# A change to a kernel

A Trainium2 kernel in raw Bass. Each change is traced through the code before it is run; then its result is given, and at the end why.

## The inputs

From the reference program:

~~~python
D_MODEL = 1024
BATCH = 1
SEQ = 512
DEPTH = 2
N_EVEN = (DEPTH + 1) // 2
N_ODD = DEPTH // 2
F32 = jnp.float32
NORM_EPS = 1e-6
D_FF = 2816
CONV_WIDTH = 4
LRU_WIDTH = D_MODEL // 2
LRU_BLOCKS = 8
LRU_BLOCK = LRU_WIDTH // LRU_BLOCKS
LRU_C = 8.0
RWKV_WIDTH = D_MODEL // 2
RWKV_HEADS = 8
RWKV_HEAD_DIM = RWKV_WIDTH // RWKV_HEADS
DECAY_RANK = 64
ICLR_RANK = 64
GATE_RANK = 128
RWKV_GN_EPS = 64e-5
SHIFT_WIDTH = 3 * RWKV_WIDTH + DECAY_RANK + ICLR_RANK + GATE_RANK
AB_IN = 2 * LRU_WIDTH + SHIFT_WIDTH
AB_MIX = LRU_WIDTH + RWKV_WIDTH
DN_HEADS = 8
DN_HEAD_DIM = 128
DN_WIDTH = DN_HEADS * DN_HEAD_DIM
DN_CHUNK = 64
C_IN = 4 * DN_WIDTH + 2 * DN_HEADS
kernel_name = 'hybrid_rglru_rwkv7_gdn_macaron'
~~~

The reference program's inputs, by name, type and shape:

~~~text
x: float32 [1, 512, 1024]
ffn_norm: float32 [2, 2, 1024]
ffn_w_gate: float32 [2, 2, 1024, 2816]
ffn_w_up: float32 [2, 2, 1024, 2816]
ffn_w_down: float32 [2, 2, 2816, 1024]
mix_norm: float32 [2, 1024]
final_norm: float32 [1024]
ab_w_in: float32 [1, 1024, 2816]
lru_conv_w: float32 [1, 4, 512]
lru_conv_b: float32 [1, 512]
lru_gate_a_w: float32 [1, 8, 64, 64]
lru_gate_a_b: float32 [1, 512]
lru_gate_x_w: float32 [1, 8, 64, 64]
lru_gate_x_b: float32 [1, 512]
lru_a_param: float32 [1, 512]
rwkv_mu: float32 [1, 1792]
rwkv_w0: float32 [1, 512]
rwkv_w2: float32 [1, 64, 512]
rwkv_a0: float32 [1, 512]
rwkv_a2: float32 [1, 64, 512]
rwkv_g2: float32 [1, 128, 512]
rwkv_k_k: float32 [1, 512]
rwkv_k_a: float32 [1, 512]
rwkv_r_k: float32 [1, 8, 64]
rwkv_ln_w: float32 [1, 512]
rwkv_ln_b: float32 [1, 512]
ab_w_out: float32 [1, 1024, 1024]
c_w_in: float32 [1, 1024, 4112]
dn_conv_w: float32 [1, 4, 3072]
dn_A_log: float32 [1, 8]
dn_dt_bias: float32 [1, 8]
dn_norm: float32 [1, 128]
c_w_out: float32 [1, 1024, 1024]
~~~

## The kernel

This version passes the check below. Parts that the changes do not touch are left out, as marked.

~~~python
from contextlib import ExitStack, contextmanager
import concourse.bass as bass
import numpy as np
from concourse import mybir
ALU = mybir.AluOpType
ACT = mybir.ActivationFunctionType
F32 = mybir.dt.float32
F32R = mybir.dt.float32r
P = 128
SEQ = 512
D_MODEL = 1024
D_FF = 2816
# ... lines 13 to 15 left out
AB_BLOCKS = 22
# ... lines 17 to 53 left out
class Steps:
    def __init__(self, eng, sem):
        self.eng, self.sem, self.base, self.n = eng, sem, 0, 0
    def inc(self, ins):
        ins.then_inc(self.sem, 1)
        self.n += 1
    def wait(self):
        self.eng.wait_ge(self.sem, self.base + self.n)
    def link(self, ins):
        self.inc(ins)
        self.wait()
# ... lines 65 to 106 left out
def hybrid_trunk_kernel(nc, x, params, const, w_gate, w_up, w_down, ab_in, ab_out, lru_a, lru_x,
                        rwkv_wa, rwkv_g, c_in, c_tail, c_out, out, plan=("ffn0", "ab", "ffn1", "ffn2", "c", "ffn3")):
    units, base = [], {}
    for phase in plan:
# ... lines 111 to 122 left out
    norm_of = {phase: n for n, phase in enumerate(plan)}
    n_norms = len(plan) + 1
    norm_cols = []
    for phase in plan:
# ... lines 127 to 132 left out
    with ExitStack() as ctx:
# ... lines 134 to 140 left out
        Q = 4 * SEQ
        X_AT = 0
        H_AT = X_AT + KB * SEQ
        ACT_AT = H_AT + 2 * KB * SEQ
# ... lines 145 to 170 left out
        def par(name, i=0):
            c = PARAMS[name][0] + i
            return PRM[:, c:c + 1]
# ... lines 174 to 191 left out
        acc_clear = sem("acc_clear")
# ... lines 193 to 199 left out
        XC, SIG = quad("XC", ACT_AT), quad("SIG", ACT_AT + Q)
        RG, IG = quad("RG", ACT_AT + 2 * Q), quad("IG", ACT_AT + 3 * Q)
        LA, LU = quad("LA", ACT_AT + 4 * Q), quad("LU", ACT_AT + 5 * Q)
        FACTORS = at("FACTORS", ACT_AT + 4 * Q, [P, 7, 4, SEQ])
        CUM, CPRE = quad("CUM", ACT_AT + 6 * Q), FACTORS[:, 0]
# ... lines 205 to 208 left out
        AL, KN, PINV = quad("AL", ACT_AT + 2 * Q), quad("KN", ACT_AT + 3 * Q), quad("PINV", ACT_AT + 5 * Q)
        T2, BV = quad("T2", ACT_AT + Q), quad("BV", ACT_AT + Q)
        VF, RF = quad("VF", ACT_AT + 9 * Q), FACTORS[:, 6]
        GG, VT = quad("GG", ACT_AT + 3 * Q), quad("VT", ACT_AT + 7 * Q)
# ... lines 213 to 264 left out
        p_ready, low_ready, small_mm, low_read = sem("p_ready"), sem("low_ready"), sem("small_mm"), sem("low_read")
        cum_ready, exp_ready, kk_sq = sem("cum_ready"), sem("exp_ready"), sem("kk_sq")
# ... lines 267 to 279 left out
        mixer_done = {"ab": sem("ab_core_done"), "c": sem("c_core_done")}
# ... lines 281 to 396 left out
        def last_use(eng, phase):
# ... lines 398 to 400 left out
            else:
                eng.wait_ge(*((z_read, AB_BLOCKS) if phase == "ab" else c_z(C_BLOCKS)))
        @block.sync
        def _(sp):
# ... lines 405 to 416 left out
            for phase in plan:
                u0 = base[phase]
# ... lines 419 to 431 left out
                else:
                    count = AB_BLOCKS if phase == "ab" else C_BLOCKS
                    for j in range(count + KB):
                        if phase == "ab" and j == RING:
                            sp.wait_ge(unit_done, u0)
# ... lines 437 to 443 left out
                        if phase == "c" and j == RING:
                            sp.wait_ge(unit_done, u0)
# ... lines 446 to 455 left out
        def _(pe):
# ... lines 457 to 513 left out
            def ffn_down(phase, i, j, first=False):
                c = base[phase] + 2 * FB + 2 * j
                pe.wait_ge(x_ready[j], KB // 2 * (norm_of[phase] + 1) + i)
# ... lines 517 to 531 left out
            def pe_first_u(q, z):
# ... lines 533 to 539 left out
                else:
                    pe.wait_ge(z_read, AB_BLOCKS)
# ... lines 542 to 572 left out
            def mix_out(phase, ready):
                n, c = norm_of[phase], base[phase] + AB_BLOCKS
                def rows_of(m, rows, wait):
                    more = (MORE_HI[:, m - 2], MORE_LO[:, m - 2]) if m in (2, 3) else None
                    unit(BANK[4 + m] if m < 4 else DOWN[m % 2], c + m, 0, (MIX_HI, MIX_LO), rows, rows[0] == 0, rows[-1] == KB - 1,
                         ready=ready if wait else None, at_col=rows[0], done=rows[-1] == KB - 1, weights=more)
# ... lines 579 to 590 left out
            for phase in plan:
# ... lines 592 to 609 left out
                if phase == "ab":
                    n, u0 = norm_of[phase], base[phase]
# ... lines 612 to 699 left out
                    def inside_outer(q, z):
# ... lines 701 to 703 left out
                        for r, a, c in four_ways:
                            cc = slice(c * CHUNK, (c + 1) * CHUNK)
                            mm = pe.matmul(head_block(4 * z + 2, r, c, upper=True), VT[a, b, cc], MKM[z][a, c, :], start=True, stop=True)
                        mm.then_inc(token_mm[z], 1)
                    for q in range(2):
# ... lines 709 to 717 left out
                        else:
# ... lines 719 to 722 left out
                            tokens_turned(4, AL, 0, upper=False, across=False)
# ... lines 724 to 764 left out
                    def key_values(c):
# ... lines 766 to 768 left out
                        for b, r in heads_of:
                            a = crossed(r) if c >= TT else r
                            mm = pe.matmul(BANK[2][r, b * CHUNK:(b + 1) * CHUNK], KT[a, b, cc], VT[a, b, cc], start=True, stop=True)
                        mm.then_inc(state_mm, 1)
                    for c in range(NCHUNK):
# ... lines 774 to 781 left out
                        else:
                            pe.wait_ge(state_ready, c)
                            for b, r in heads_of:
                                mm = pe.matmul(scan_block(b, crossed(r) if b % 2 else r), CPRE[r, b, cc], SH[r, c, b, :], start=True, stop=True)
# ... lines 786 to 821 left out
                if phase == "c":
                    n, u0 = norm_of[phase], base[phase]
                    dense = iter(range(4 * C_BLOCKS))
                    def slot():
# ... lines 826 to 828 left out
                        unit(c_bank(t), u0 + t, 0, H_PARTS, (2 * k, 2 * k + 1), k == 0, k == 3, norm=n if t == 0 else None,
# ... lines 830 to 1052 left out
                    def mixed_rows(m, rows):
# ... lines 1054 to 1058 left out
                        unit(BANK[(0, 1, 3, 6)[m]] if m < 4 else DOWN[m % 2], u0 + C_BLOCKS + m, 0, (C_HI, C_LO), rows, rows[0] == 0,
# ... lines 1060 to 1070 left out
            n = n_norms - 1
# ... lines 1072 to 1086 left out
        def _(act):
            def split_hi(c, i, done=None, dst=None):
                cols = units[c][1]
                act.wait_ge(w_landed[c % RING], 16 * (c // RING + i + 1))
                if done is not None:
                    act.wait_ge(unit_done, done)
                elif fits(c + 4 * i - SPLIT + 1):
                    act.wait_ge(unit_done, c + 4 * i - SPLIT + 1)
                act.activation(WS[:, 0, c % SPLIT, 0:cols] if dst is None else dst, RAW[:, c % RING, 0:cols], ACT.Copy).then_inc(hi_ready, 1)
# ... lines 1096 to 1103 left out
            def residual(n, i, j):
                act.wait_ge(x_ready[j], KB // 2 * n + i + 1)
                square(n, i, j)
                if n < n_norms - 1:
# ... lines 1108 to 1127 left out
            def tokens_copied(dst, b, first, upper, written):
                act.wait_ge(tr_mm, written)
                act.activation(row_by_head(dst[:, b, :]), two_banks(first, upper=upper), ACT.Copy).then_inc(tr_read, 1)
# ... lines 1131 to 1139 left out
            def act_inverse(q):
                tokens_copied((KT, BT)[q], 0, 4, False, 4 * q + 5)
# ... lines 1142 to 1145 left out
                for l in range(1, 4):
                    level_copied(q, 0, l)
                    tokens_copied((KT, BT)[q], l, 2, False, 4 * q + 5 + l)
# ... lines 1149 to 1155 left out
            act.wait_ge(acc_clear, 1)
            act.activation(SMALL[:, 0, :], ACC[:, 0:4], ACT.Square)
            split_hi(0, 0)
            for i in range(KB // 2):
# ... lines 1160 to 1164 left out
                if i == 0:
                    split_hi(1, 0)
# ... lines 1167 to 1171 left out
            split_hi(2, 0)
            for i, j in ((2, 1), (3, 0), (3, 1)):
                square(0, i, j)
            split_hi(3, 0)
            act.activation(SMALL[:, 1, :], PRM[:, 0:4], ACT.Sqrt, scale=0.0)
            for phase in plan:
                if base[phase]:
                    if norm_of[phase] == 1:
                        act.activation(ONES_R[:, :], con("ones"), ACT.Copy).then_inc(ones_split, 1)
                    sum_split(norm_of[phase])
                    split_hi(base[phase] + 2, 0)
                root(norm_of[phase])
                if phase.startswith("ffn"):
                    def up(i, j, first=False):
                        if first and base[phase]:
                            split_hi(base[phase] + 3, 0)
                        elif not first:
                            split_hi(base[phase] + 2 * j + 2, i)
                        ffn_act(phase, i, j)
                        if not first:
                            split_hi(base[phase] + 2 * j + 3, i)
                        ffn_hi(phase, i, j)
                    def down(i, j):
                        for k in range(2):
                            split_next(base[phase] + 2 * FB + 2 * j + 2 + k, i)
                        residual(norm_of[phase] + 1, i, j)
                    def split_next(c, i):
                        if isinstance(i, int):
                            c, i = c + 4 * i, 0
                        if not isinstance(i, int) or c < n_units:
                            split_hi(c, i)
# ... lines 1203 to 1209 left out
                    for j in range(2):
                        split_hi(up_last + 2 * j + 2, 0)
                        ffn_act(phase, i, j)
                        split_hi(up_last + 2 * j + 3, 0)
# ... lines 1214 to 1227 left out
                if phase == "ab":
                    n, u0 = norm_of[phase], base[phase]
                    def sigmoids(k):
                        for b in range(4):
                            act.wait_ge(gate_mm, 4 * k + b + 1)
                            act.activation((RG, IG)[k][:, b, :], aux_bank(4 * k + b)[:, :], ACT.Sigmoid,
                                           bias=par(("lru_gate_a_b", "lru_gate_x_b")[k], b)).then_inc(gate_read, 1)
                    def decays(b):
                        for k in range(2):
                            m = 2 * b + k
                            act.wait_ge(small_mm, m + 1)
                            act.activation((SIG, AL)[k][:, b, :], aux_bank(8 + m)[:, :], ACT.Sigmoid,
                                           bias=par(("rwkv_w0", "rwkv_a0")[k], b)).then_inc(low_read, 1)
                    def conv_start(t):
                        act.wait_ge(z_read, t + 1)
# ... lines 1243 to 1250 stand in the diff
                            act.wait_ge(z_read, t + 1)
                            if t == 14:
                                act.wait_ge(norm_sum_mm, 4)
                            act.activation(ab_place(t), PAD[:, t % 2, 3:3 + SEQ], ACT.Copy,
                                           scale=KEEP[:, ab_mix(t):ab_mix(t) + 1]).then_inc(z_kept, 1)
                        if t >= 18:
# ... lines 1257 to 1261 left out
                        if t == 7:
# ... lines 1263 to 1266 left out
                            for b in range(4):
                                step.inc(act.activation(LA[:, b, :], RG[:, b, :], ACT.Exp, scale=LRU_NSCALE[:, b:b + 1]))
                            for b in range(4):
                                step.inc(act.activation(LU[:, b, :], RG[:, b, :], ACT.Tanh, scale=LRU_SCALE[:, b:b + 1]))
                        if t == 8:
# ... lines 1272 to 1274 left out
                            step.wait()
                            act.activation(CUM[:, :, :], LA[:, :, :], ACT.Square).then_inc(lru_sq, 1)
# ... lines 1277 to 1280 left out
                            act.activation(LU[:, :, :], LU[:, :, :], ACT.Sqrt).then_inc(lru_root, 1)
                        if t == 11:
                            decays(3)
                        if t == 10:
                            act.wait_ge(p_ready, 6)
                            for b in range(4):
                                act.activation(KKSQ[:, b, :], KF[:, b, :], ACT.Square, scale=par("rwkv_k_k", b)).then_inc(kk_sq, 1)
# ... lines 1288 to 1293 stand in the diff
                            act.wait_ge(cum_ready, 1)
                            act.activation(PINV[:, :, :], CUM[:, :, :], ACT.Exp, scale=DECAY_C).then_inc(exp_ready, 1)
                        if t == 15:
                            act.wait_ge(exp_ready, 1)
# ... lines 1298 to 1306 stand in the diff
                    for c in range(NCHUNK):
                        act.wait_ge(solve_mm, c + 1)
                        act.activation(by_pair(GT[:, :, c * CHUNK:(c + 1) * CHUNK]), scan_banks(upper=True), ACT.Copy).then_inc(solve_read, 1)
                        if c in (5, 6):
                            split_hi(u0 + AB_BLOCKS + c - 5, 0)
                    act.wait_ge(out_mm, 4)
                    for m in (2, 3):
                        split_hi(u0 + AB_BLOCKS + m, 0, done=u0 + AB_BLOCKS, dst=MORE_HI[:, m - 2, :])
# ... lines 1315 to 1325 left out
                if phase == "c":
                    n, u0 = norm_of[phase], base[phase]
# ... lines 1328 to 1330 left out
                    def piece():
                        g = next(pieces)
                        t, k = g // 4 - 1, g % 4
                        if k == 0 and 1 <= t < C_BLOCKS:
                            split_hi(u0 + t + 2, 0)
                        if k == 1 and 0 <= t < 24:
# ... lines 1337 to 1340 left out
                            act.activation(c_place(t)[:, :], PAD[:, t % 2, 3:3 + SEQ], ACT.Copy,
                                           scale=par("dn_conv_w", 72 + C_ORDER[t])).then_inc(c_tap.sem, 1)
# ... lines 1343 to 1359 left out
                    def roots(p):
                        if p < 4:
                            act.wait_ge(*c_kn(p + 1))
                            step.inc(act.activation(LNK, KSS, ACT.Ln))
                        if p:
                            act.wait_ge(*c_ov(p))
                            step.inc(act.activation(RN, OV, ACT.Ln))
                        step.wait()
# ... lines 1368 to 1371 left out
                    def heads_back(p):
                        for s in range(2):
                            act.wait_ge(*c_ot_mm(2 * p + s + 1))
                            act.activation(O[:, 2 * p + s, :], banks(s)[2][:, :], ACT.Copy, scale=par("dn_norm")).then_inc(c_o.sem, 1)
# ... lines 1376 to 1513 left out
                    split_hi(u0 + C_BLOCKS + 2, 0, done=u0 + C_BLOCKS, dst=MORE_C_HI[:, 0, :])
                    for g in range(4):
                        piece()
                    split_hi(u0 + C_BLOCKS + 3, 0, done=u0 + C_BLOCKS, dst=MORE_C_HI[:, 1, :])
# ... lines 1518 to 1520 left out
                if phase in ("ab", "c"):
                    c0 = base[phase] + (AB_BLOCKS if phase == "ab" else C_BLOCKS)
                    act.wait_ge(mixer_done[phase], 1)
                    for m in range(KB):
                        if m < 2:
                            split_hi(c0 + m + 4, 0, done=c0 + m + 1)
                        elif m in (4, 5):
                            split_hi(c0 + m + 2, 0)
                        elif m >= 6 and c0 + m + 2 < n_units:
                            split_hi(c0 + m + 2, 0)
                        residual(norm_of[phase] + 1, m // 2, m % 2)
# ... lines 1532 to 1534 left out
        def _(pool):
            def residual(n, i, j):
# ... lines 1537 to 1541 left out
                pool.tensor_tensor(ACC[:, :], ACC[:, :], US[:, j, :], ALU.add).then_inc(acc_ready[j], 1)
            def clear(n):
                if n:
                    pool.wait_ge(sum_ready, n)
                pool.memset(ACC[:, :], 0.0).then_inc(acc_clear, 1)
                pool.wait_ge(acc_clear, n + 1)
            def squares(n):
# ... lines 1549 to 1555 left out
                if 0 < n < n_norms - 1:
                    pool.wait_ge(h_ready[1], KB // 2 * (n + 1))
                    residual(n, KB // 2 - 1, 1)
            def triangle(q, z):
# ... lines 1560 to 1563 left out
                pool.tensor_tensor(w["TM"][:, :, :], w["TT"][:, :, :], half("ident"), ALU.subtract).then_inc(tm_ready[z], 1)
# ... lines 1565 to 1571 left out
            def branch_lo(b):
                pool.wait_ge(ya_hi, b + 1)
                pool.tensor_tensor(YA_LO[:, b, :], GG[:, b, :], YA_HI[:, b, :].bitcast(F32), ALU.subtract).then_inc(ya_lo, 1)
# ... lines 1575 to 1580 left out
            def stage(q, l):
                if l == 1:
                    pool.wait_ge(hi_ready, base["ab"] + AB_BLOCKS)
                    pool.wait_ge(lo_ready, base["ab"] + AB_BLOCKS)
# ... lines 1585 to 1587 left out
                pool.tensor_copy(STAGE[:, 0, :], (KF, AL)[q][:, l, :]).then_inc(staged, 1)
            step = Steps(pool, pool_step)
            clear(0)
            for phase in plan:
                if phase == "ab":
# ... lines 1593 to 1599 left out
                    fold(0, CPRE, 2)
# ... lines 1601 to 1610 left out
                    fold(1, CPRE, 2)
# ... lines 1612 to 1615 left out
                if phase == "c":
                    pool.wait_ge(unit_done, base[phase])
                    pool.memset(XTF_C[:, :, :], 0.0).then_inc(c_xtf_zero.sem, 1)
                    for p in range(HEADS // 2):
# ... lines 1620 to 1624 left out
                        pool.tensor_tensor(C_TM[:, :, :], C_TM[:, :, :], half("ident"), ALU.subtract).then_inc(c_tm.sem, 1)
                        for l in range(1, 5):
                            pool.wait_ge(*c_u_mm(5 * p + l))
                            for s in range(2):
# ... lines 1629 to 1636 left out
                                    pool.tensor_tensor(CS[s]["KDT"][p % 2][:, :, :], CS[s]["KDT"][p % 2][:, :, :], token_cols(KDEC[:, :, h]),
                                                       ALU.mult).then_inc(c_kdt.sem, 1)
                                if l == 4:
                                    pool.wait_ge(*c_vtok(2 * p + s + 1))
                                    pool.wait_ge(*c_sqk(p + 1))
                                    pool.tensor_tensor(CS[s]["RHS"][:, :, 0:P], CS[s]["RHS"][:, :, 0:P], token_cols(SQK[:, s, :]),
# ... lines 1643 to 1649 stand in the diff
        @block.vector
        def _(vec):
            def split_more(c, m, high, low):
                vec.wait_ge(hi_ready, c + m + 1)
                vec.tensor_tensor(low[:, m - 2, :], RAW[:, (c + m) % RING, 0:KB * P], high[:, m - 2, :].bitcast(F32),
                                  ALU.subtract).then_inc(lo_ready, 1)
            def split_lo(c, i):
                cols = units[c][1]
                vec.wait_ge(hi_ready, c + 4 * i + 1)
                vec.tensor_tensor(WS[:, 1, c % SPLIT, 0:cols], RAW[:, c % RING, 0:cols],
                                  WS[:, 0, c % SPLIT, 0:cols].bitcast(F32), ALU.subtract).then_inc(lo_ready, 1)
# ... lines 1661 to 1665 left out
            def residual_add(n, i, j, bank, factor, done):
                vec.wait_ge(unit_done, done)
                vec.scalar_tensor_tensor(X[:, 2 * i + j, :], bank[:, :], factor, X[:, 2 * i + j, :],
                                         ALU.mult, ALU.add).then_inc(x_ready[j], 1)
            def square_added(n, i, j):
# ... lines 1671 to 1675 left out
                vec.tensor_tensor(ACC[:, :], ACC[:, :], US[:, j, :], ALU.add).then_inc(acc_ready[j], 1)
            def residual_split(n, i, j, squares=False):
                q = KB // 2 * n + i
                vec.wait_ge(x_ready[j], q + 1)
                if fits(q):
                    vec.wait_ge(h_ready[j], q)
                w = norm_cols[n] + j + 2 * i
                vec.tensor_scalar(GS[:, j, :], X[:, 2 * i + j, :],
                                  PRM[:, w:w + 1] if isinstance(i, int) else PRM[:, bass.ds(w, 1)],
                                  None, ALU.mult).then_inc(hw_ready[j], 1)
                if squares:
                    square_added(n, i, j)
                vec.wait_ge(hhi_ready[j], q + 1)
                vec.tensor_tensor(H[:, 1, 2 * i + j, :], GS[:, j, :], H[:, 0, 2 * i + j, :].bitcast(F32),
                                  ALU.subtract).then_inc(h_ready[j], 1)
# ... lines 1691 to 1705 left out
            def product_lo(phase, i, j):
                q = ffn_index[phase] * (FB // 2) + i
                vec.wait_ge(ahi_ready[j], q + 1)
                vec.tensor_tensor(A[:, 1, 2 * i + j, :], US[:, j, :], A[:, 0, 2 * i + j, :].bitcast(F32),
                                  ALU.subtract).then_inc(act_ready[j], 1)
# ... lines 1711 to 1728 left out
            for i in range(KB // 2):
                for j in range(2):
                    w = norm_cols[0] + 2 * i + j
                    vec.wait_ge(hhi_ready[j], i + 1)
                    vec.scalar_tensor_tensor(H[:, 1, 2 * i + j, :], X[:, 2 * i + j, :], PRM[:, w:w + 1],
                                             H[:, 0, 2 * i + j, :].bitcast(F32), ALU.mult, ALU.subtract).then_inc(h_ready[j], 1)
# ... lines 1735 to 1738 left out
            vec.wait_ge(acc_clear, 1)
# ... lines 1740 to 1745 left out
            for phase in plan:
                if base[phase]:
                    vec.wait_ge(sum_hi, norm_of[phase])
                    vec.tensor_tensor(SUM_LO[:, :], ACC[:, :], SUM_HI[:, :].bitcast(F32), ALU.subtract).then_inc(sum_lo, 1)
                split_lo(base[phase] + 2 if base[phase] else 3, 0)
                inverse_root(norm_of[phase])
                vec.wait_ge(rstd_ready, norm_of[phase] + 1)
                if phase.startswith("ffn"):
# ... lines 1754 to 1761 left out
                        if not first:
                            split_lo(c + 2 * j + 3, 0 if isinstance(i, int) else i)
                        product_lo(phase, i, j)
                    def down(i, j):
                        c = base[phase] + 2 * FB + 2 * j
                        split_next(c + 2, i)
# ... lines 1768 to 1774 stand in the diff
                        for j in range(2):
# ... lines 1776 to 1781 stand in the diff
                    if phase == before_ab:
                        mu = PARAMS["rwkv_mu"][0]
                        step.inc(vec.tensor_scalar(KEEP[:, :], PRM[:, mu:mu + 14], -1.0, 1.0, ALU.mult, ALU.add))
                        S = [SMALL[:, k, :] for k in range(16)]
                        vec.wait_ge(sp_act, 1)
                        step.link(vec.tensor_scalar(S[2], S[1], 1.0, None, ALU.add))
                        vec.sem_inc(sp_vec, 1)
                        step.link(vec.tensor_scalar(S[4], S[2], 1.0, None, ALU.subtract))
                        step.link(vec.tensor_scalar(S[5], S[4], 0.0, None, ALU.is_equal))
                        step.link(vec.tensor_tensor(S[4], S[4], S[5], ALU.add))
                        step.link(vec.reciprocal(S[6], S[4]))
                        vec.wait_ge(sp_act, 2)
                        step.link(vec.tensor_tensor(S[7], S[3], S[5], ALU.add))
# ... lines 1795 to 1798 left out
                        step.link(vec.tensor_tensor(S[7], S[7], S[8], ALU.add))
# ... lines 1800 to 1803 left out
                if phase == "ab":
                    n, u0 = norm_of[phase], base[phase]
# ... lines 1806 to 1809 left out
                    def z_block(t):
                        if t >= 20:
                            vec.wait_ge(silu_done, t - 19)
                        vec.wait_ge(unit_done, u0 + t + 1)
                        vec.tensor_tensor(PAD[:, t % 2, 3:3 + SEQ], ab_bank(t)[:, :], RSTD[:, :], ALU.mult).then_inc(z_read, 1)
                    def conv(t):
                        pad, dst = PAD[:, t % 2, :], XC[:, t, :]
                        vec.wait_ge(conv_begun, t + 1)
                        for k in (2, 1, 0):
                            ins = vec.scalar_tensor_tensor(dst, pad[:, k:k + SEQ], par("lru_conv_w", 4 * k + t), dst,
                                                           ALU.mult, ALU.add)
# ... lines 1821 to 1824 left out
                    def shift(t):
                        dst = ab_place(t)
                        vec.wait_ge(z_kept, t - 3)
                        vec.scalar_tensor_tensor(dst, PAD[:, t % 2, 2:2 + SEQ], par("rwkv_mu", ab_mix(t)), dst,
                                                 ALU.mult, ALU.add).then_inc(p_ready, 1)
                        vec.wait_ge(p_ready, t - 3)
                    def scan_branch(b):
                        step.link(vec.tensor_tensor_scan(XC[:, b, :], LA[:, b, :], IG[:, b, :], 0.0, ALU.mult, ALU.add))
                    def cumulate(b):
                        vec.wait_ge(low_read, 2 * b + 1)
                        step.inc(vec.tensor_tensor_scan(CUM[:, b, :], CST[:, NCONST - SEQ:NCONST], SIG[:, b, :], 0.0,
                                                        ALU.mult, ALU.add))
                    split_lo(u0 + 3, 0)
                    z_block(0)
                    z_block(1)
                    for t in range(4):
                        split_lo(u0 + t + 4, 0)
# ... lines 1842 to 1845 left out
                    def bonus(b):
                        vec.wait_ge(bon_mm, b + 1)
                        vec.tensor_tensor(BV[:, b, :], aux_bank(24 + b)[:, :], VF[:, b, :], ALU.mult).then_inc(bv_ready, 1)
                    for t in range(6, AB_BLOCKS):
                        if t == AB_BLOCKS - 1:
                            for b in range(4):
                                bonus(b)
                        z_block(t)
                        if t < AB_BLOCKS - 2:
                            split_lo(u0 + t + 2, 0)
                        if t < 18:
                            shift(t)
                        if t == 9:
                            vec.wait_ge(lru_sq, 1)
                            vec.scalar_tensor_tensor(flat(LU), flat(CUM), 1.0, flat(LU), ALU.add, ALU.mult).then_inc(lru_u2, 1)
                            vec.wait_ge(gate_read, 8)
                            step.link(vec.tensor_tensor(IG[:, :, :], IG[:, :, :], XC[:, :, :], ALU.mult))
                        if t == 10:
                            vec.wait_ge(lru_root, 1)
                            step.link(vec.tensor_tensor(IG[:, :, :], IG[:, :, :], LU[:, :, :], ALU.mult))
# ... lines 1866 to 1872 left out
                        if t == 12:
                            for b in range(4):
                                vec.wait_ge(norm_sum_mm, b + 1)
                                vec.tensor_scalar(KN[:, b, :], aux_bank(16 + b)[:, :], 1e-24, None, ALU.max).then_inc(ss_max, 1)
                        if t == 13:
                            cumulate(2)
# ... lines 1879 to 1884 stand in the diff
                            vec.wait_ge(inv_norm_ready, 1)
                            for b in range(4):
                                step.inc(vec.scalar_tensor_tensor(KN[:, b, :], KF[:, b, :], par("rwkv_k_k", b), KN[:, b, :],
                                                                  ALU.mult, ALU.mult))
# ... lines 1889 to 1898 stand in the diff
                            vec.tensor_tensor(CPRE[:, :, :], CPRE[:, :, :], KN[:, :, :], ALU.mult).then_inc(fm_ready, 1)
                        if t == 18:
                            step.link(vec.scalar_tensor_tensor(flat(KF), flat(T2), 1.0, flat(KF), ALU.add, ALU.mult))
                        if t == 19:
                            for b in range(4):
                                vec.scalar_tensor_tensor(T2[:, b, :], RF[:, b, :], par("rwkv_r_k", b), KF[:, b, :],
                                                         ALU.mult, ALU.mult).then_inc(bon_in, 1)
                            vec.tensor_tensor(AL[:, :, :], AL[:, :, :], PINV[:, :, :], ALU.mult).then_inc(fm_ready, 1)
                        if t == 20:
                            step.link(vec.tensor_copy(PEND[:, :, :], CUM[:, :, :].rearrange("p b (c k) -> p b c k", k=CHUNK)[:, :, :, CHUNK - 1]))
                            vec.wait_ge(bon_in, 4)
                            for src, factor in ((RF, CUM), (KF, PINV)):
# ... lines 1911 to 1956 left out
                    for c in range(NCHUNK):
                        if c:
                            g = GT[:, :, c * CHUNK:(c + 1) * CHUNK]
                            vec.wait_ge(predict_mm, c)
                            vec.tensor_tensor(by_pair(g), by_pair(g), scan_banks(), ALU.add).then_inc(predict_added, 1)
                        if c < NCHUNK - 1:
                            kept = BANK[2][:, 0:4 * CHUNK].rearrange("p (b v) -> p b v", v=CHUNK)
                            if c:
# ... lines 1965 to 1967 left out
                                vec.tensor_tensor(SDEC[:, :, :], SDEC[:, :, :], kept, ALU.add).then_inc(kept_read, 1)
# ... lines 1969 to 1973 left out
                            vec.tensor_tensor(SH[:, c + 1, :, :], SDEC[:, :, :],
                                              BANK[3][:, 0:4 * CHUNK].rearrange("p (b v) -> p b v", v=CHUNK),
                                              ALU.subtract).then_inc(state_ready, 1)
                            vec.wait_ge(state_ready, c + 1)
                    for b in range(4):
                        vec.wait_ge(out_mm, b + 1)
                        vec.tensor_tensor(YF[:, b, :], BANK[4 + b][:, :], YI[:, b, :], ALU.add).then_inc(out_read, 1)
                    for b in range(4):
                        vec.wait_ge(mean_mm, b + 1)
                        vec.wait_ge(out_read, b + 1)
                        vec.scalar_tensor_tensor(DF[:, b, :], BANK[b][:, :], -1.0 / CHUNK, YF[:, b, :],
                                                 ALU.mult, ALU.add).then_inc(dev_ready, 1)
                    split_lo(u0 + AB_BLOCKS, 0)
                    split_lo(u0 + AB_BLOCKS + 1, 0)
                    for m in (2, 3):
                        split_more(u0 + AB_BLOCKS, m, MORE_HI, MORE_LO)
                    def mixed_rest(b):
                        vec.wait_ge(mixed_hi, b + 1)
                        vec.tensor_tensor(YB_LO[:, b, :], YF[:, b, :], YB_HI[:, b, :].bitcast(F32),
                                          ALU.subtract).then_inc(mixed_lo, 1)
                    vec.wait_ge(decay_ready, 1)
                    for b in range(4):
                        step.link(vec.tensor_tensor(DF[:, b, :], DF[:, b, :], TMPQ[:, b, :], ALU.mult))
                        step.link(vec.scalar_tensor_tensor(DF[:, b, :], DF[:, b, :], par("rwkv_ln_w", b), BV[:, b, :], ALU.mult, ALU.add))
                        vec.wait_ge(g_mm, b + 1)
                        vec.scalar_tensor_tensor(YF[:, b, :], DF[:, b, :], par("rwkv_ln_b", b), BANK[b][:, :],
                                                 ALU.add, ALU.mult).then_inc(mixed_ready, 1)
# ... lines 2001 to 2006 left out
                if phase == "c":
                    n, u0 = norm_of[phase], base[phase]
# ... lines 2009 to 2013 left out
                    vec.tensor_tensor(CTS[:, 1, :, :], CT[:, :, :], CTS[:, 0, :, :].bitcast(F32), ALU.subtract).then_inc(c_tail_lo.sem, 1)
                    def tail():
                        vec.wait_ge(*c_tail_mm(2))
                        for k in range(2):
                            step.inc(vec.tensor_copy(TL[:, 10 + k], BANK[7][:, 0:64].rearrange("p (t k h) -> p t k h", t=TT, k=2)[:, :, k, :]))
                        step.wait()
                        vec.sem_inc(tail_scaled.sem, 1)
                        db = PARAMS["dn_dt_bias"][0]
                        vec.tensor_tensor(TL[:, 4], TL[:, 11], PRM[:, db:db + HEADS].unsqueeze(1).to_broadcast([P, TT, HEADS]),
                                          ALU.add).then_inc(tail_scaled.sem, 1)
                        vec.wait_ge(*al_act(1))
                        step.link(vec.tensor_scalar(TL[:, 7], TL[:, 6], 1.0, None, ALU.add))
                        vec.sem_inc(al_vec.sem, 1)
                        step.link(vec.tensor_scalar(TL[:, 12], TL[:, 7], 1.0, None, ALU.subtract))
                        step.link(vec.tensor_scalar(TL[:, 13], TL[:, 12], 0.0, None, ALU.is_equal))
                        step.link(vec.tensor_tensor(TL[:, 12], TL[:, 12], TL[:, 13], ALU.add))
                        step.link(vec.reciprocal(TL[:, 14], TL[:, 12]))
                        vec.wait_ge(*al_act(3))
                        step.link(vec.tensor_tensor(TL[:, 15], TL[:, 8], TL[:, 13], ALU.add))
# ... lines 2033 to 2036 left out
                        step.link(vec.tensor_tensor(TL[:, 15], TL[:, 15], TL[:, 16], ALU.add))
# ... lines 2038 to 2045 left out
                    def mixed_rest(h):
                        vec.wait_ge(*c_hi(h + 1))
                        vec.tensor_tensor(C_LO[:, h, :], O[:, h, :], C_HI[:, h, :].bitcast(F32), ALU.subtract).then_inc(c_lo.sem, 1)
                    def piece():
# ... lines 2050 to 2053 left out
                        if k == 0 and 0 <= t < C_BLOCKS:
                            vec.wait_ge(unit_done, u0 + t + 1)
# ... lines 2056 to 2059 left out
                        if k == 1 and 1 <= t < C_BLOCKS:
                            split_lo(u0 + t + 2, 0)
                        if k == 2 and dst is not None:
                            vec.wait_ge(*c_z(t + 1))
                            vec.wait_ge(*c_tap(t + 1))
                            for r in (2, 1):
                                step.wait()
                                step.inc(vec.scalar_tensor_tensor(dst[:, :], pad[:, r:r + SEQ], par("dn_conv_w", 24 * r + C_ORDER[t]),
                                                                  dst[:, :], ALU.mult, ALU.add))
                        if k == 2 and 0 <= t - 26 < 6:
                            gate(t - 26)
                        if k == 3 and dst is not None:
                            step.wait()
                            vec.scalar_tensor_tensor(dst[:, :], pad[:, 0:SEQ], par("dn_conv_w", C_ORDER[t]), dst[:, :],
                                                     ALU.mult, ALU.add).then_inc(c_conv.sem, 1)
                        u = t - 1
                        if k == 3 and 0 <= u < C_BLOCKS:
                            x_ = KQV[u // 6 % 2][u % 6 // 2][u % 2][:, :] if u < 24 else GATE_C[:, u % 4, :]
                            vec.wait_ge(*c_tanh(u + 1))
                            vec.scalar_tensor_tensor(x_, TANH[:, :], 1.0, x_, ALU.add, ALU.mult).then_inc(c_silu.sem, 1)
                    def banks(s):
                        return BANK[2 + 3 * s:5 + 3 * s]
                    def key_norms(p):
# ... lines 2083 to 2085 left out
                        step.link(vec.tensor_scalar(KSS, KEY_SUMS, 4 * EPS, None, ALU.add))
# ... lines 2087 to 2090 left out
                    def query_norms(p):
                        vec.wait_ge(*c_qsq(2 * p + 2))
                        vec.tensor_scalar(QN[p % 2], QUERY_SUMS, 4 * EPS, P * EPS, ALU.add, ALU.mult).then_inc(c_qn.sem, 1)
                    def out_sums(p):
# ... lines 2095 to 2099 left out
                        vec.scalar_tensor_tensor(OV, OSS, 1.0 / P, QN[p % 2], ALU.mult, ALU.add).then_inc(c_ov.sem, 1)
# ... lines 2101 to 2113 left out
                    def decay_differences(p):
                        for s in range(2):
# ... lines 2116 to 2119 left out
                            for j in range(TT):
                                ins = vec.scalar_tensor_tensor(CS[s]["DT"][:, j, :], banks(s)[2][:, j * P:(j + 1) * P],
                                                               GSUM[:, j, h:h + 1], con("future"), ALU.subtract, ALU.min)
                            ins.then_inc(c_dd.sem, 1)
                    def core(p):
# ... lines 2125 to 2130 left out
                        for s in range(2):
# ... lines 2132 to 2134 left out
                            for j, c in enumerate(cols):
                                ins = vec.scalar_tensor_tensor(CS[s]["TT"][:, j, :], b1[:, c], BR2[p % 2][:, s, j:j + 1],
# ... lines 2137 to 2183 left out
                        for s in range(2):
# ... lines 2185 to 2187 left out
                            for k in range(2):
                                ins = vec.scalar_tensor_tensor(CS[s]["MT"][:, k, :], con("ident"), CD[:, k + 1, h:h + 1], b2[:, cols[k]],
                                                               ALU.mult, ALU.subtract)
# ... lines 2191 to 2193 left out
                            vec.tensor_tensor(QQ[s][:, P:SEQ], QQ[s][:, P:SEQ], b1[:, 0:3 * P], ALU.subtract).then_inc(c_qw.sem, 1)
                        piece()
                        for k in range(2):
                            for s in range(2):
# ... lines 2198 to 2200 left out
                                vec.tensor_tensor(CS[s]["NS"][:, k + 1, :], CS[s]["NS"][:, k + 1, :], b2[:, cols[2 + k]],
                                                  ALU.add).then_inc(c_state.sem, 1)
# ... lines 2203 to 2206 left out
                    for g in range(32):
# ... lines 2208 to 2214 left out
                        if g == 29:
# ... lines 2216 to 2219 left out
                            vec.tensor_tensor(TL[:, 18], TL[:, 19], GSUM, ALU.subtract).then_inc(gtok_ready.sem, 1)
# ... lines 2221 to 2231 left out
                    split_more(u0 + C_BLOCKS, 2, MORE_C_HI, MORE_C_LO)
                    for g in range(3):
                        piece()
                    split_more(u0 + C_BLOCKS, 3, MORE_C_HI, MORE_C_LO)
# ... lines 2236 to 2241 left out
                if phase in ("ab", "c"):
                    c0 = base[phase] + (AB_BLOCKS if phase == "ab" else C_BLOCKS)
                    vec.wait_ge(acc_clear, norm_of[phase] + 2)
                    for m in range(KB):
                        bank = BANK[(0, 1, 3, 6)[m]] if phase == "c" and m < 4 else BANK[4 + m] if phase == "ab" and m < 4 else DOWN[m % 2]
                        if m in (4, 5):
                            split_lo(c0 + m + 2, 0)
                        residual_add(norm_of[phase] + 1, m // 2, m % 2, bank, 1.0, c0 + m + 1)
# ... lines 2250 to 2253 left out
                        if norm_of[phase] + 1 < n_norms - 1:
                            residual_split(norm_of[phase] + 1, m // 2, m % 2, squares=True)
            n = n_norms - 1
# ... lines 2257 to 2260 left out
            vec.tensor_tensor(LAST_SUM, LAST_ROOT, BANK[7][:, 0:TT], ALU.add).then_inc(sums_added, 1)
# ... lines 2262 to 2282 left out
~~~

## The check

Each version is built for the chip and then run in the instruction-level simulator with its race detector on. The run must end, and the outputs must be finite and agree with the reference within bounds. A version can fail by a data race, a semaphore race, a deadlock, NaN or inf, wrong values, a read of memory that it has not written, or a refusal by the build. The simulator fills memory that was never written with NaN and refuses most reads of bytes that still belong to an earlier tile.

## Change 1, to the kernel above

~~~diff
--- before.py
+++ after.py
@@ -1243,8 +1243,11 @@
                         act.activation(XC[:, t, :], PAD[:, t % 2, 3:3 + SEQ], ACT.Identity, scale=par("lru_conv_w", 12 + t),
                                        bias=par("lru_conv_b", t)).then_inc(conv_begun, 1)
                     for t in range(1, AB_BLOCKS):
-                        if t < AB_BLOCKS - 2:
+                        if t < AB_BLOCKS - 2 and t != 14:
                             split_hi(u0 + t + 2, 0)
+                        if t == 20:
+                            for b in range(4):
+                                tokens_copied(VT, b, (6, 2)[b // 2], b % 2 == 1, b // 2 * 2 + 2)
                         if t <= 4:
                             conv_start(t - 1)
                         if 4 <= t < 18:
@@ -1288,6 +1291,7 @@
                         if t == 13:
                             act.wait_ge(ss_max, 4)
                             step.link(act.activation(KN[:, :, :], KN[:, :, :], ACT.Ln, scale=float(2.0 ** 20)))
+                            split_hi(u0 + 16, 0)
                             act.activation(KN[:, :, :], KN[:, :, :], ACT.Exp, scale=-0.5,
                                            bias=float(10 * np.log(2.0))).then_inc(inv_norm_ready, 1)
                         if t == 14:
@@ -1298,9 +1302,6 @@
                             act.wait_ge(cum_ready, 2)
                             act.activation(CUM[:, :, :], CUM[:, :, :], ACT.Exp, scale=-DECAY_C).then_inc(exp_ready, 1)
                             act.activation(CPRE[:, :, :], CPRE[:, :, :], ACT.Exp, scale=-DECAY_C).then_inc(exp_ready, 1)
-                        if t == 20:
-                            for b in range(4):
-                                tokens_copied(VT, b, (6, 2)[b // 2], b % 2 == 1, b // 2 * 2 + 2)
                     act.wait_ge(unit_done, u0 + AB_BLOCKS)
                     for q in range(2):
                         act_inverse(q)
@@ -1643,7 +1644,7 @@
                                                        ALU.mult).then_inc(c_v.sem, 1)
                 if phase == "c":
                     pool.wait_ge(*c_silu(C_BLOCKS))
-                if phase in ("ab", "c"):
+                if norm_of[phase] + 1 < n_norms - 1:
                     clear(norm_of[phase] + 1)
                 else:
                     squares(norm_of[phase] + 1)
@@ -1768,7 +1769,7 @@
                         residual_add(norm_of[phase] + 1, i, j, DOWN[j], 0.5, c + 4 * i + 2)
                         split_next(c + 3, i)
                         if norm_of[phase] + 1 < n_norms - 1:
-                            residual_split(norm_of[phase] + 1, i, j)
+                            residual_split(norm_of[phase] + 1, i, j, squares=True)
                     for j in range(2):
                         up(0, j, base[phase], first=j == 0)
                     with vec.Fori(1, FB // 2 - 1) as i:
@@ -1776,6 +1777,8 @@
                             up(i, j, base[phase])
                     for j in range(2):
                         up(FB // 2 - 1, j, base[phase] + 4 * (FB // 2 - 1))
+                    if norm_of[phase] + 1 < n_norms - 1:
+                        vec.wait_ge(acc_clear, norm_of[phase] + 2)
                     with vec.Fori(0, KB // 2 - 1) as i:
                         for j in range(2):
                             down(i, j)
@@ -1879,6 +1882,10 @@
                             cumulate(3)
                             step.wait()
                             vec.sem_inc(cum_ready, 1)
+                            for b in range(4):
+                                vec.wait_ge(low_read, 2 * b + 2)
+                                step.inc(vec.tensor_scalar(T2[:, b, :], AL[:, b, :], -1.0, par("rwkv_k_a", b), ALU.add, ALU.mult))
+                            step.wait()
                         if t == 14:
                             vec.tensor_tensor(CPRE[:, :, :], CUM[:, :, :], SIG[:, :, :], ALU.subtract).then_inc(cum_ready, 1)
                         if t == 15:
@@ -1889,10 +1896,6 @@
                             step.wait()
                         if t == 16:
                             vec.wait_ge(cum_ready, 2)
-                            for b in range(4):
-                                vec.wait_ge(low_read, 2 * b + 2)
-                                step.inc(vec.tensor_scalar(T2[:, b, :], AL[:, b, :], -1.0, par("rwkv_k_a", b), ALU.add, ALU.mult))
-                            step.wait()
                             step.link(vec.tensor_tensor(AL[:, :, :], AL[:, :, :], KN[:, :, :], ALU.mult))
                         if t == 17:
                             vec.wait_ge(exp_ready, 3)
~~~

### Trace

1. Hunks in order.
- ACT `t` loop: `split_hi(u0 + t + 2, 0)` is skipped at t=14. The four `tokens_copied(VT, ...)` move from the end of t=20 to near its start.
- ACT t=13: `split_hi(u0 + 16, 0)` is inserted between the Ln and Exp on KN.
- Old ACT copies of VT are removed.
- Pool: `clear` replaces `squares` after every phase except the last.
- Vector ffn `down`: `squares=True`, so Vector adds squares from US into ACC. A wait on `acc_clear` is added before the down loop.
- Vector t=13: the T2 computation is inserted (reads AL, writes T2). It is removed at t=16.

2. Does moving split 16 break the count in `hi_ready`? Trip 13 issues split u0+15, then u0+16. Trip 14 issues none, and trip 15 issues u0+17. The numbering stays consecutive, and `split_lo(u0 + 16)` on Vector at t=14 still waits for `hi_ready` u0+17. The slot reuse wait sits inside `split_hi` (`unit_done, c - SPLIT + 1`), so the WS slot is guarded at either position.

3. Can the earlier split 16 block ACT before `inv_norm_ready`? Vector needs that semaphore only at t=15, after z_block(15). The split needs a unit before 16, whose Vector work (z_block, split_lo) precedes t=15. The PE order is left out, but no printed line forms a cycle.

4. VT copies at t=20: they wait for `tr_mm` 2, then 4. They now precede ACT's own work for block 20. Vector's `z_block(20)` needs `silu_done` 1 and `z_block(21)` needs 2; if the omitted t>=18 lines give one per trip, trips 18 and 19 supply both. The PE transposes of VF are not fully printed. Nothing printed shows them depending on the silu of block 20. ACT is strict FIFO, so the copies remain before `act_inverse`.

5. Pool clear: for ffn0, norm 0, `clear(1)` waits `sum_ready` 1, clears ACC, and raises `acc_clear` to 2. Vector waits for `norm_of + 2` = 2. For ab, norm 1, `clear(2)` gives 3 and Vector waits for 3. For the last phase, norm 5, n_norms is 7 and 6 < 6 is false, so `squares(6)` stays and the Vector wait is skipped. The counts agree.

6. Do two engines add the squares? Pool no longer calls `squares` for those ffn phases, and Vector's `square_added` raises the same `acc_ready[j]`. Its waits (lines 1671 to 1675), with a loop register for i, are left out. The ab and c tails use it with ints, after the same ACT `residual`. No fault is shown here.

7. T2 at t=13: addresses are `SIG = quad("SIG", ACT_AT + Q)` and `T2 = quad("T2", ACT_AT + Q)`. They are the same bytes, four blocks of 512 columns. Who still reads SIG after t=13? In the new order Vector does:
- t=13: `cumulate(2)`, `cumulate(3)` read SIG into CUM; `step.wait()`; `cum_ready` goes to 1.
- t=13: for b=0..3, wait `low_read` 2, 4, 6, 8, then T2[b] = (AL[b] - 1) * k_a, followed by `step.wait()`.
- t=14: `vec.tensor_tensor(CPRE, CUM, SIG, ALU.subtract)`.
The subtraction now reads T2 values where the decay sigmoid was. For b=0, the middle blocks and b=3 alike, all of SIG is overwritten.

8. Does any line refill SIG between? `decays(b)` writes SIG and AL. The last call, `decays(3)`, is at ACT t=11, and the `low_read` 8 wait orders it before T2[3]. So no refill happens, and the waits can be met without a deadlock.

9. Is it a race instead? SIG readers `cumulate` finish before the T2 writes through `step.wait()`. The T2 writes finish before the t=14 read through the second `step.wait()`. AL is complete at `low_read` 8 and is multiplied by KN only at t=16. Every access is ordered, so the detector has nothing here.

10. Value effect: the correct CPRE is the cumulative sum before the token, CUM - sigmoid. The new one is CUM - (a - 1) * k_a, where a is a sigmoid, so with positive k_a the term is negative. It passes through `Exp` with `-DECAY_C` and multiplies KN, then feeds the scan's `predict` matmul and the triangle. The exponent shifts by DECAY_C times the difference of the two terms, at every token. Every factor stays finite, and the shift is large against rounding. It reaches the rwkv half of the mix and the output.

11. Weighing: the T2/SIG overlap is certain on every schedule and fully ordered, giving finite wrong numbers. The possible hazards at the VT copies and the dynamic `square_added` rest on unseen lines and show no fault. Forecast: the run ends and the comparison with the reference fails.

Verdict before the run: it gives wrong values (chance of passing: 4 in 100).

### Result

The version read memory that it had not written, or went out of bounds.

~~~text
RuntimeError: Attempt to read data for sbuf tensor SIG_63 (id: 20) accessed memory that's potentially conflicting with
  - T2_78 (line 140, 
~~~

## Trying a fix

Step 7 found this fault: the message's `SIG_63` is the tile the t=14 subtraction reads, and `T2_78` the one written over it at t=13; the text is cut after "line 140,". The T2 block must follow that read and its `cum_ready` 2.

~~~diff
--- before.py
+++ after.py
@@ -1883,10 +1883,11 @@
                             step.wait()
                             vec.sem_inc(cum_ready, 1)
+                        if t == 14:
+                            vec.tensor_tensor(CPRE[:, :, :], CUM[:, :, :], SIG[:, :, :], ALU.subtract).then_inc(cum_ready, 1)
+                            vec.wait_ge(cum_ready, 2)
                             for b in range(4):
                                 vec.wait_ge(low_read, 2 * b + 2)
                                 step.inc(vec.tensor_scalar(T2[:, b, :], AL[:, b, :], -1.0, par("rwkv_k_a", b), ALU.add, ALU.mult))
                             step.wait()
-                        if t == 14:
-                            vec.tensor_tensor(CPRE[:, :, :], CUM[:, :, :], SIG[:, :, :], ALU.subtract).then_inc(cum_ready, 1)
                         if t == 15:
                             vec.wait_ge(inv_norm_ready, 1)
~~~

The subtraction completes before `cum_ready` reaches 2, so T2 now takes over bytes whose last printed SIG read is finished, and AL is still unmultiplied until t=16. No semaphore total changes, and T2 stays earlier than before the change. The new wait depends only on Vector's own work. What remains is a fault hidden behind the first one, in the moved VT copies or in `square_added` with a loop register, whose lines are partly left out. A pass is likely. Chance of passing: 80 in 100.

The patched version passed the check.

The run confirms that T2 may take the bytes once the t=14 subtraction is complete; the patched version was not run on a chip. The patch cures the fault. The added `vec.wait_ge(cum_ready, 2)` holds the T2 writes until the subtraction is complete, and it makes the same wait at t=16 redundant. T2 gives up its place ahead of the subtraction but stays two trips earlier than before the change. By the printed lines the old place at t=16 would also do. The other hunks passed only together.

## Why change 1 failed

The deciding rule comes from the stated check: most reads of bytes that belong to another tile are refused, this one among them, and no missing order is needed for that. Before the change, the T2 block stood at t=16 behind `vec.wait_ge(cum_ready, 2)`, two trips after the last printed read of the old name.

A chip would be harmed (not run): by the code's own addresses, the subtraction would take T2's values in place of the decay sigmoid.

The trace in hindsight. Step 7 found the true lines, and step 8 closed the only refill. Step 9 stopped short: "Every access is ordered, so the detector has nothing here." That holds for a race, which is all it tested. It did not ask what the check does when a buffer is read under its old name after another has taken its bytes. The two names on one address and the order of the two trips settled that before the run.

Steps 10 and 11 then carried the program on to a comparison that it never reaches. The wrong arithmetic is what a chip would compute, but here the refused read ends the run first. Step 10 argued the sign only for a positive `k_a`, which no printed line gives; the corruption does not depend on its sign.

Step 1 says that `clear` replaces `squares` after every phase except the last. The old condition `if phase in ("ab", "c"):` already sent those two phases to `clear`, so the replacement concerns only ffn0, ffn1 and ffn2.

The counts recounted in steps 2 and 5 hold.

To carry over. When a change moves a write to an earlier point or a read to a later one, list every buffer name whose bytes overlap and find the last read under each. Once another name has been written over the bytes, and the old name has not written them again, this check refuses most reads under the old name, even ordered ones, before any value is compared.
